# Hybrid recurrent and attention block with a routed sixteen-expert feed-forward layer

A Trainium2 kernel in Tile, and a series of changes to it. Each change is traced through the code, then its result is given.

The kernel mixes 256 tokens (two tiles of 128) through recurrent and attention heads, adds the output projection to `x2`, and routes every token to experts in four groups. The loop over 16 experts gathers up to 64 tokens per expert by one-hot matmuls, streams gate and up weights into the PSUM tiles `ga` and `up`, and adds every expert's scattered result but the last's to `acc` one iteration later. The last expert is handled in four blocks of 512 columns: `spread` adds a block to `acc`, sums its squares into `fs` and forms `y`, and a final scale by `rf` precedes the stores. The PSUM pool of this phase fills eight banks: two one-bank "pt" slots, two two-bank "two" slots, and one bank each for `ga` and `up`. Dependencies between tile accesses become semaphore waits, except between two TensorE instructions, which get queue order only; `mmo` and `transpose` keep their program order on TensorE, and a `tc.If` branch runs the experts again and adds to `acc` when one has more than 64 tokens.

## The inputs

The reference program's inputs, by name, type and shape:

~~~text
x: float32 [1, 256, 2048]
norm_mix_g: float32 [1, 2048]
w_in: float32 [1, 2048, 7168]
hgrn_lb_logits: float32 [2, 1024]
hgrn_out_norm_g: float32 [1, 128]
w_out: float32 [1, 2048, 2048]
norm_ffn_g: float32 [1, 2048]
w_group_router: float32 [1, 2048, 4]
b_group_router: float32 [1, 4]
w_expert_router: float32 [1, 4, 2048, 4]
b_expert_router: float32 [1, 4, 4]
w_gate: float32 [1, 16, 2048, 1024]
w_up: float32 [1, 16, 2048, 1024]
w_down: float32 [1, 16, 1024, 2048]
final_norm_g: float32 [2048]
~~~

## The kernel

This version passes the check below. Parts that the changes do not touch are left out, as marked.

~~~python
from collections import deque
from contextlib import ExitStack, nullcontext
import concourse.bass as bass
import concourse.tile as tile
from concourse import mybir
from concourse.bass import ds
from concourse._compat import with_exitstack
F32 = mybir.dt.float32
F32R = mybir.dt.float32r
BF16 = mybir.dt.bfloat16
I32 = mybir.dt.int32
U8 = mybir.dt.uint8
AF = mybir.ActivationFunctionType
ALU = mybir.AluOpType
AX = mybir.AxisListType
PSUM = bass.MemoryType.PSUM
P = 128
T = 256
NT = 2
D = 2048
NC = D // P
H = 8
DH = 128
NG = 4
NE = 16
DE = 1024
CAP = 64
EPS = 1e-6
SCALE = DH ** -0.5
FAR = 1000.0
LEVELS = (1, 2, 4, 8, 16, 32, 64)
# ... lines 32 to 39 left out
):
    nc = tc.nc
    mm = nc.tensor.matmul
    V = nc.vector
    S = nc.scalar
    cst = ctx.enter_context(tc.tile_pool(name="cst", bufs=1, side="left"))
    xpool = ctx.enter_context(tc.tile_pool(name="xpool", bufs=1, side="left"))
    cm = tc.alloc_tile_pool(name="cm", bufs=1, side="right")
    arena = ctx.enter_context(tc.tile_pool(name="arena", bufs=1, side="left"))
    pm = tc.alloc_tile_pool(name="pm", bufs=1, space=PSUM)
    def single(s, shape, dtype=F32, name="ar"):
        return arena.tile(shape, dtype, name=name, tag=f"s{s}")
    def double(d, shape, dtype=F32, name="ar"):
        return arena.tile(shape, dtype, name=name, tag=f"d{d}")
    shared = {k: double(k, [P, 2, 2048], name=f"sh{k}") for k in (1, 2, 3, 8)}
    def half(s):
        if s == 0:
            return single(0, [P, 2048], name="sg")
        return shared[s[0]][:, s[1]]
    def pair(s):
        t = half(s).rearrange("p (a b) -> p a b", a=2)
        return t[:, 0], t[:, 1]
    def pbig():
        return pm.tile([P, 1024], F32, name="pp", tag="pp", bufs=2)
    def psmall():
        return pm.tile([P, 512], F32, name="pw", tag="pw", bufs=3)
# ... lines 66 to 79 left out
    lastraw = None
    def issue_raw(i, hs=None):
        nonlocal lastraw
        if i < len(wseq):
            src, c, k, col = wseq[i]
            w = 2048 // k
            raw = half((8, i % 2)).rearrange("p (k w) -> p k w", k=k)
            for h in hs or ((0, k),):
                lastraw = nc.sync.dma_start(
                    out=raw[:, h[0]:h[1]], in_=src[:, c + h[0]:c + h[1], col:col + w]).ins
            raws[i] = raw
    X = xpool.tile([P, NT, D], F32, name="X")
    xv = x[0].rearrange("(n p) d -> p n d", p=P)
    grow = cm.tile([16, P], F32, name="grow")
    S.dma_start(out=grow, in_=norm_mix_g.rearrange("o (c p) -> (o c) p", p=P))
    rows = cm.tile([32, P], F32, name="rows")
    frow = cst.tile([16, P], F32, name="frow")
    def load_x(a, b):
        nc.sync.dma_start(out=X[:, :, a:b], in_=xv[:, :, a:b])
# ... lines 99 to 102 left out
    def more_raw(a, b):
        nc.sync.dma_start(out=first_raw[:, a:b], in_=src0[:, c0_ + a:c0_ + b, col0_:col0_ + 512])
# ... lines 105 to 114 left out
    gfe = cst.tile([P, NC], F32, name="gfe")
    ident = cst.tile([P, P], F32, name="ident")
# ... lines 117 to 119 left out
    ones_f = cm.tile([P, 1], F32, name="ones_f")
    nc.gpsimd.memset(ones_f, 1.0)
    masks = {}
    for m in LEVELS[:5]:
        nb = 64 // m
        mf = cm.tile([P, nb, m], F32, name="mf", tag="mf", bufs=2)
# ... lines 126 to 130 left out
        mk = cm.tile([P, nb, m], U8, name=f"mask{m}")
        nc.gpsimd.tensor_copy(mk, mf)
        masks[m] = mk
    dist0 = cm.tile([P, P], F32, name="dist0")
    dist1 = cm.tile([P, T], F32, name="dist1")
# ... lines 136 to 141 left out
    slot = cst.tile([P, P], F32, name="slot")
    nc.gpsimd.iota(slot.rearrange("p (a s) -> p a s", a=2), pattern=[[0, 2], [1, CAP]],
                   base=-int(FAR), channel_multiplier=0, allow_small_or_imprecise_dtypes=True)
    before = cst.tile([P, P], BF16, name="before")
# ... lines 146 to 148 left out
    ones = cst.tile([P, P], BF16, name="ones")
    nc.gpsimd.memset(ones, 1.0)
    fold = cst.tile([P, 20], F32, name="fold")
# ... lines 152 to 155 left out
    trif = cst.tile([P, 4, 4], F32, name="trif")
# ... lines 157 to 159 left out
    tri = cst.tile([P, 4, 4], U8, name="tri")
    nc.gpsimd.tensor_copy(tri, trif)
    ssq = cst.tile([P, NT, 5], F32, name="ssq")
    small8 = cst.tile([P, 8], F32, name="small8")
    rf = small8[:, 0:2]
    nc.gpsimd.memset(rf, 1.0)
    rin = cm.tile([P, NT], F32, name="rin")
    def rstd(dst, src, width):
        V.tensor_scalar(dst, src, 1.0 / width, EPS, ALU.mult, ALU.add)
        V.reciprocal(dst, dst)
        S.activation(dst, dst, AF.Sqrt)
# ... lines 171 to 175 left out
    cols = cst.tile([P, 48], F32, name="cols")
    gmix = cols[:, 0:16]
    gffn = cols[:, 16:32]
    def columns(dst, src, k):
        pc = psmall()
        nc.tensor.transpose(pc[:, :k], src, ident[:k, :k])
        return V.tensor_copy(dst, pc[:, :k])
    wps = psmall()
    def warm(k):
        for i in range(k):
            tc.keep_in_program_order(mm(wps[:, 0:P], ident, ident, start=True, stop=True))
# ... lines 187 to 190 left out
    def step(k=1):
        while k and bgq:
            try:
                next(bgq[0])
                k -= 1
            except StopIteration:
                bgq.popleft()
    def drain():
        while bgq:
            step()
# ... lines 201 to 205 left out
    NEARLY = len(early_loads)
# ... lines 207 to 209 left out
    def source(idx, a, b):
        e, kind, i = pieces[idx]
        if kind < 2:
            return (w_gate, w_up)[kind][0, e].rearrange("(b p q) f -> p b q f", p=P, q=4)[
                :, i, a:b, :]
        return w_down[0, e].rearrange("(z p j) d -> p z j d", p=P, j=4)[
            :, i // 2, i % 2 * 2 + a:i % 2 * 2 + b, :]
# ... lines 217 to 248 left out
    def units():
# ... lines 250 to 253 left out
        for hf in range(2):
# ... lines 255 to 275 left out
            yield t[:, 0], t[:, 1]
    def proj_t(hook=None):
        pp = pbig()
        def put(*a, **kw):
            r = mm(*a, **kw)
            if hook:
                tc.keep_in_program_order(r)
# ... lines 283 to 331 left out
    rd = cm.tile([P, 2, T], F32, name="rd")
    rB = rd[:, 0]
    dg = rd[:, 1].rearrange("p (n t) -> p n t", n=NT)
    lb = cm.tile([P, H], F32, name="lb")
    lbc = cm.tile([P, H], F32, name="lbc")
    gno = cm.tile([P, DH], F32, name="gno")
    bias = cst.tile([P, 20], F32, name="bias")
    wr = cm.tile([P, NC, 32], F32, name="wr")
    nc.gpsimd.memset(wr, 0.0)
    gfr = cm.tile([P, NC], F32, name="gfr")
    def early():
        for i in range(4):
            for n in range(NT):
                with tc.issue_after(h_last[0]):
                    jk = cst.tile([P, 512], BF16, name="jk", tag="jk", bufs=1)
# ... lines 347 to 358 left out
        lbm = cm.tile([P, H], F32, name="lbm")
        lbe = cm.tile([P, 2, H], F32, name="lbe")
# ... lines 361 to 370 left out
    def later_load(dst, src):
        small.append(lambda: nc.sync.dma_start(out=dst, in_=src))
# ... lines 373 to 386 left out
    def hgrn(f, k, q, AT, sc, later):
# ... lines 388 to 397 left out
        G = f
        go = 0
        for m in LEVELS:
# ... lines 401 to 421 left out
            if m < 64:
# ... lines 423 to 426 left out
                G = G2
# ... lines 428 to 447 left out
        os_ = cm.tile([P, NT, 4], F32, name="os", tag="os", bufs=2)
        for n in range(NT):
# ... lines 450 to 456 left out
            for h in range(4):
                jk = cm.tile([P, DH], BF16, name="jko", tag="jko", bufs=2)
# ... lines 459 to 480 left out
    def attention(g, qT, kT, s1, sc, later):
# ... lines 482 to 498 left out
        mx = cm.tile([P, 8], F32, name="mx", tag="mx", bufs=2)
        sm = cm.tile([P, 8], F32, name="sm", tag="sm", bufs=2)
        V.tensor_reduce(mx[:, 0:4], s0, AX.X, ALU.max)
        V.tensor_reduce(mx[:, 4:8], s1, AX.X, ALU.max)
        V.tensor_scalar(mx, mx, -SCALE, None, ALU.mult)
        for n, s in ((0, s0), (1, s1)):
            for h in range(4):
                i = 4 * n + h
                S.activation(s[:, h], s[:, h], AF.Exp, bias=mx[:, i:i + 1], scale=SCALE,
                             accum_out=sm[:, i:i + 1])
        yield
        V.reciprocal(sm, sm)
        for n, s in ((0, s0), (1, s1)):
            for h in range(4):
                i = 4 * n + h
                V.tensor_scalar(s[:, h], s[:, h], sm[:, i:i + 1], None, ALU.mult)
        yield
        while "vA" not in later:
            yield
        vA = later["vA"]
        for h2 in range(2):
            po = psmall().rearrange("p (h t) -> p h t", h=2)
            for k in range(2):
                h = 2 * h2 + k
                pT = sc[:, 512 + 384 * h:896 + 384 * h].rearrange("p (b t) -> p b t", b=3)
                pa = psmall().rearrange("p (b t) -> p b t", b=4)
                nc.tensor.transpose(pa[:, 0], s0[:, h], ident)
                nc.tensor.transpose(pa[:, 1], s1[:, h, 0:P], ident)
                nc.tensor.transpose(pa[:, 2], s1[:, h, P:T], ident)
                S.activation(pT, pa[:, 0:3], AF.Copy)
                yield
                hs = slice(h * DH, (h + 1) * DH)
                mm(po[:, k], vA[:, 0, hs], pT[:, 0:2].rearrange("p b t -> p (b t)"),
                   start=k == 0, stop=False, skip_group_check=True)
                mm(po[:, k, P:T], vA[:, 1, hs], pT[:, 2], start=False, stop=k == 1,
                   skip_group_check=True)
            cs = slice(4 * g + 2 * h2, 4 * g + 2 * h2 + 2)
            S.activation(oTh[0][:, cs], po, AF.Copy)
            V.tensor_tensor(oTl[0][:, cs], po, oTh[0][:, cs].bitcast(F32), ALU.subtract)
            yield
    def heads(t):
        return t.rearrange("p (h t) -> p h t", h=4)
    def tiles(t):
        return t.rearrange("p (n f) -> p n f", n=NT)
    def att_block(g, a, hook=None):
        later = {}
        kT, qT = map(heads, pair(a[0]))
# ... lines 546 to 553 left out
        V.tensor_tensor(qT, ps, rBh, ALU.mult)
        bgq.append(attention(g, qT, kT, s1, half(a[2]), later))
        ps = proj_n(hTh, hTl)
        for n in range(NT):
            S.activation(vA[:, n], ps[:, n], AF.Copy, scale=rin[:, n:n + 1])
        later["vA"] = vA
    def rec_block(g, a):
# ... lines 561 to 565 left out
        for h in range(4):
            hh = 4 * g + h
            V.tensor_scalar(f[:, h], f[:, h], lbc[:, hh:hh + 1], lb[:, hh:hh + 1],
                            ALU.mult, ALU.add)
        V.tensor_scalar(k, f, -1.0, 1.0, ALU.mult, ALU.add)
        ps = proj_t()
        q, qs = map(heads, pair(a[1]))
# ... lines 573 to 576 left out
        AT = AT.rearrange("p (h n t) -> p h n t", h=4, n=NT)
        vv = tiles(vv)
        o, sg = pair(a[3])
        later["o_"] = o.rearrange("p (n h e) -> p n h e", n=NT, h=4)
        bgq.append(hgrn(f, k, q, AT, half(a[4]), later))
        ps = proj_n(hTh, hTl)
        for n in range(NT):
            S.activation(vv[:, n], ps[:, n], AF.Copy, scale=rin[:, n:n + 1])
        later["vv"] = vv
        ps = proj_n(hTh, hTl)
        sg = tiles(sg)
        for n in range(NT):
            S.activation(sg[:, n], ps[:, n], AF.Sigmoid, scale=rin[:, n:n + 1])
            V.scalar_tensor_tensor(sg[:, n], ps[:, n], rin[:, n:n + 1], sg[:, n],
                                   ALU.mult, ALU.mult)
# ... lines 592 to 597 left out
    pl = pm.tile([64, T], F32, name="pl")
    x2 = X
    def mmo(*a, **k):
        tc.keep_in_program_order(mm(*a, **k))
    def transpose(dst, src):
        tc.keep_in_program_order(nc.tensor.transpose(dst, src, ident))
    plt = [None]
    sq4 = small8[:, 4:6]
    def out_block(b, col, w, pp, last):
        bs = slice(col, col + w)
        for n in range(NT):
            V.tensor_tensor(x2[:, n, bs], x2[:, n, bs], pp[:, n], ALU.add)
            if last:
                jk = cst.tile([P, 512], BF16, name="jk", tag="jk", bufs=1)
                S.activation(jk[:, 0:w], x2[:, n, bs], AF.Square, accum_out=ssq[:, n, b:b + 1])
        yield
        if not last:
            return
        k = w // P
        for j in range(0, k, 2):
            xT = xTs[xi[0] % 2]
            xi[0] += 1
            xj = x2[:, :, bs].rearrange("p n (q j) -> p n j q", j=k)
            if b == 4:
                for n in range(NT):
# ... lines 623 to 626 left out
                for n in range(NT):
                    for i in range(2):
                        mmo(plt[0][:, n], xT[:, i, n * P:(n + 1) * P],
                            wr[:, col // P + j + i, 0:20], start=False, stop=i == 1,
                            skip_group_check=True)
                return
            pt = psmall().rearrange("p (j t) -> p j t", j=2)
            for i in range(2):
                for n in range(NT):
                    nc.tensor.transpose(pt[:, i, n * P:(n + 1) * P], xj[:, n, j + i], ident)
            V.tensor_copy(xT, pt)
            yield
            for i in range(2):
# ... lines 640 to 642 left out
        if b == 3:
            V.tensor_reduce(sq4, ssq[:, :, 0:4], AX.X, ALU.add)
            V.tensor_scalar(sq4, sq4, EPS * D, None, ALU.add)
            lt = dist1[0:64]
            V.tensor_copy(lt, pl)
            plt[0] = psmall()[:, :40].rearrange("p (n e) -> p n e", n=NT)
            for n in range(NT):
                mm(plt[0][:, n], lt[:, n * P:(n + 1) * P], fold[0:64], start=n == 0, stop=False,
                   skip_group_check=True)
            yield
    xTs = [cm.tile([P, 2, T], F32, name="xT"), rd]
    xi = [0]
    for hf, blocks in ((0, half0), (1, half1)):
        for b, (col, w) in enumerate(blocks):
            pp = proj_n(oTh, oTl, 8 * hf, 8 * hf + 8, w)
            bgq.append(out_block(b, col, w, pp, hf == 1))
        if hf == 0:
            tc.keep_in_program_order(S.activation(rf[:, 0:1], rf[:, 0:1], AF.Sqrt))
    drain()
    while nxt < NEARLY:
        load()
    busy = pbig()
    def keep_busy(k, ps, lhs, rhs):
        for i in range(k):
            mmo(ps[0:lhs.shape[1], 0:P], lhs, rhs, start=True, stop=True)
    keep_busy(3, busy, ident, ident)
    r2 = small8[:, 2:4]
    V.tensor_tensor(r2, sq4, ssq[:, :, 4], ALU.add)
    V.reciprocal(r2, r2)
    S.activation(r2, r2, AF.Sqrt, scale=float(D))
    Z = cst.tile([P, 5, NT, 4], F32, name="Z")
    for n in range(NT):
        V.scalar_tensor_tensor(Z[:, :, n], plt[0][:, n].rearrange("p (g e) -> p g e", g=5),
                               r2[:, n:n + 1], bias.rearrange("p (g e) -> p g e", g=5),
                               ALU.mult, ALU.add)
    Zf = Z.rearrange("p g n e -> p (g n) e")
    ma = cst.tile([P, 10], F32, name="ma")
    vm = cst.tile([P, 10], F32, name="vm")
    tmp = cst.tile([P, 10, 4], F32, name="tmp")
    rank = cst.tile([P, 10, 4], F32, name="rank")
    M2 = cst.tile([P, 8, 4], F32, name="M2")
    E2 = cst.tile([P, 8, 4], F32, name="E2")
    G1 = cst.tile([P, 8], F32, name="G1")
    G1n = G1.rearrange("p (g n) -> p n g", n=NT)
    keep_busy(6, busy, Z.rearrange("p g n e -> p (g n e)"), ident)
    wins = dist1[:, 0:160].rearrange("p (a b c) -> p a b c", a=10, b=4)
    ties = xTs[0].rearrange("p j t -> p (j t)")[:, 0:160].rearrange("p (a b c) -> p a b c", a=10, b=4)
# ... lines 690 to 692 left out
    V.copy_predicated(wins, tri.unsqueeze(1).to_broadcast([P, 10, 4, 4]), ties)
    V.tensor_reduce(rank, wins, AX.X, ALU.add)
    V.tensor_scalar(G1n, rank[:, 8:10], 0.0, None, ALU.is_equal)
    gm = G1.rearrange("p (g n) -> p g n", n=NT).unsqueeze(3).to_broadcast([P, 4, NT, 4])
    selb = cst.tile([P, 4, NT, 4], BF16, name="selb")
    V.scalar_tensor_tensor(selb.rearrange("p g n e -> p (g n) e"), rank[:, 0:8], 2.0,
                           G1.unsqueeze(2).to_broadcast([P, 8, 4]), ALU.is_lt, ALU.mult)
    pr = psmall()[:, :48].rearrange("p (a g e) -> p a g e", a=3, g=4)
    mmo(pr[:, 0], before, selb[:, :, 0], start=True, stop=True)
    mmo(pr[:, 1], ones, selb[:, :, 0], start=True, stop=False)
    mmo(pr[:, 1], before, selb[:, :, 1], start=False, stop=True)
    mmo(pr[:, 2], ones, selb[:, :, 0], start=True, stop=False)
    mmo(pr[:, 2], ones, selb[:, :, 1], start=False, stop=True)
    keep_busy(3, busy, ident, ident)
    rk = cst.tile([P, NT, 4, 4], F32, name="rk")
    for n in range(NT):
        V.scalar_tensor_tensor(rk[:, n], selb[:, :, n], -FAR, pr[:, n], ALU.mult, ALU.add)
    rk4 = rk
    rk = rk.rearrange("p n g e -> p n (g e)")
    cmax = cst.tile([P, 1], F32, name="cmax")
    gs = small8[:, 4:6]
    fac = cst.tile([P, 8], F32, name="fac")
    comb = cst.tile([P, 4, NT, 4], F32, name="comb")
    over = cst.tile([P, NT, 4, 4], F32, name="over")
    cmaxi = cst.tile([1, 1], I32, name="cmaxi")
    def cmax_of_ranks():
        with tc.issue_after(pg_last[0]):
            V.tensor_reduce(cmax, prc, AX.X, ALU.max)
            V.tensor_copy(cmaxi, cmax[:1])
    def weights_of_routes():
        V.tensor_reduce(ma, Zf, AX.X, ALU.max)
        V.tensor_scalar(M2, rank[:, 0:8], 2.0, None, ALU.is_lt)
        V.tensor_tensor(Zf, Zf, ma.unsqueeze(2).to_broadcast([P, 10, 4]), ALU.subtract)
        S.activation(Zf, Zf, AF.Exp)
        V.tensor_tensor(E2, Zf[:, 0:8], M2, ALU.mult)
        V.tensor_reduce(fac, E2, AX.X, ALU.add)
        V.reciprocal(fac, fac)
        V.tensor_reduce(gs, Zf[:, 8:10], AX.X, ALU.add)
        V.reciprocal(gs, gs)
        V.tensor_tensor(tmp[:, 8:10], Zf[:, 8:10], G1n, ALU.mult)
        V.tensor_reduce(vm[:, 8:10], tmp[:, 8:10], AX.X, ALU.max)
        V.tensor_tensor(gs, gs, vm[:, 8:10], ALU.mult)
        facv = fac.rearrange("p (g n) -> p g n", g=4)
# ... lines 736 to 741 left out
    prc = tmp.rearrange("p a e -> p (a e)")[:, 0:16]
    S.activation(prc, pr[:, 2].rearrange("p g e -> p (g e)"), AF.Copy)
    cm.release()
    pm.release()
    mp = tc.alloc_tile_pool(name="mp", bufs=1, side="right")
    pq = tc.alloc_tile_pool(name="pq", bufs=1, space=PSUM)
    def advance():
        if nxt < len(loads):
            load()
    def piece(e, kind, i):
        return loaded.pop((e * 3 + kind) * 4 + i)
    def pscr():
        return pq.tile([P, 512], F32, name="pt", tag="pt", bufs=2)
    def ptwo(name):
        return pq.tile([P, 2, 512], F32, name=name, tag="two", bufs=2)
    pg_last = [None]
    xg_made = []
    def gather_matrix(e):
        pg = mp.tile([P, NT, CAP], F32, name="pg")
        for n in range(NT):
            pg_last[0] = V.tensor_scalar(pg[:, n], slot[:, :CAP], rk[:, n, e:e + 1],
                                         r2[:, n:n + 1], ALU.is_equal, ALU.mult).ins
        return pg
    def gather(pg):
        xn = mp.tile([P, 2, 512], F32, name="xn")
        for j in range(2):
            ps = pscr()
            for n in range(NT):
                for z in range(2):
                    b = 2 * j + z
                    mmo(ps[64 * z:64 * z + 64], pg[:, n], x2[:, n, b * 512:(b + 1) * 512],
                        start=n == 0, stop=n == 1)
            S.activation(xn[:, j], ps, AF.Copy)
        return xn
    def turn(xn):
        xg = mp.tile([P, NC, CAP], F32, name="xg")
        for j in range(2):
            pt = pscr().rearrange("p (q z s) -> p q z s", q=4, z=2)
            xq = xn[:, j].rearrange("s (p q) -> s q p", q=4)
            for q in range(4):
                transpose(pt[:, q].rearrange("p z s -> p (z s)"), xq[:, q])
            for z in range(2):
                c0 = (2 * j + z) * 4
                V.tensor_tensor(xg[:, c0:c0 + 4], pt[:, :, z],
                                gfe[:, c0:c0 + 4].unsqueeze(2).to_broadcast([P, 4, CAP]),
                                ALU.mult)
        return xg
    def gather_turned(xg, pg, b, q0, q1, pt):
        xb = x2[:, :, b * 512:(b + 1) * 512].rearrange("t n (p q) -> t n q p", q=4)
        for q in range(q0, q1):
            for n in range(NT):
                mmo(pt[:, q], xb[:, n, q], pg[:, n], start=n == 0, stop=n == 1)
        if q1 == 4:
            xg_made.append(V.tensor_tensor(
                xg[:, 4 * b:4 * b + 4], pt,
                gfe[:, 4 * b:4 * b + 4].unsqueeze(2).to_broadcast([P, 4, CAP]), ALU.mult).ins)
    def scatter_matrix(e):
        pcm = mp.tile([P, NT, P], F32, name="pcm")
        for n in range(NT):
            V.tensor_scalar(pcm[:, n], slot, rk[:, n, e:e + 1], comb[:, e // 4, n, e % 4:e % 4 + 1],
                            ALU.is_equal, ALU.mult)
        pt = pscr().rearrange("p (n s) -> p n s", n=4)
        for n in range(NT):
            transpose(pt[:, n], pcm[:, n])
        pT = mp.tile([P, NT, P], F32, name="pT")
        V.tensor_copy(pT, pt[:, 0:2])
        return pT
    acc = [None, None]
    def scatter(e, pT, osb):
        for j in range(2):
            for n in range(NT):
                ps = ptwo("psc")
                for z in range(2):
                    lo = 64 * z
                    mmo(ps[:, z], pT[lo:lo + 64, n], osb[lo:lo + 64, j], start=True, stop=True)
                bs = slice(j * 1024, (j + 1) * 1024)
                V.tensor_tensor(acc[n][:, bs], x2[:, n, bs] if e == 0 else acc[n][:, bs],
                                ps.rearrange("p z f -> p (z f)"), ALU.add)
    def stream(ps, xg, e, kind):
        for i in range(4):
            for h, wt in enumerate(piece(e, kind, i)):
                for k in range(2):
                    c = 4 * i + 2 * h + k
                    for z in range(2):
                        o = k * 1024 + z * 512
                        mmo(ps[64 * z:64 * z + 64], xg[:, c], wt[:, o:o + 512],
                            start=c == 0, stop=c == NC - 1)
                if (e, kind, i) == (0, 0, 0):
# ... lines 830 to 832 left out
            yield i
    out_v = out[0].rearrange("(n p) d -> p n d", p=P)
    fs = cst.tile([P, NT, 4], F32, name="fs")
    def final_gain():
        gf = single(1, [P, D], name="gf")
        for q in range(4):
            ps = pscr().rearrange("p (c f) -> p c f", c=4)
            for c in range(4):
                mmo(ps[:, c], ident[0:16, 4 * q + c:4 * q + c + 1].to_broadcast([16, P]), frow,
                   start=True, stop=True)
            S.activation(gf[:, q * 512:(q + 1) * 512], ps.rearrange("p c f -> p (c f)"), AF.Copy)
        return gf
    pg = gather_matrix(0)
    cmax_of_ranks()
    xg = mp.tile([P, NC, CAP], F32, name="xg")
    def pturn():
        return pscr()[:, 0:256].rearrange("p (q s) -> p q s", q=4)
    gather_turned(xg, pg, 0, 0, 4, pturn())
    pt1 = pturn()
    gather_turned(xg, pg, 1, 0, 2, pt1)
    pend = None
    work = None
    for e in range(NE):
        ga = pq.tile([P, 512], F32, name="ga")
        up = pq.tile([P, 512], F32, name="up")
        for i in stream(ga, xg, e, 0):
            if e == 0 and i == 0:
                gather_turned(xg, pg, 1, 2, 4, pt1)
                gather_turned(xg, pg, 2, 0, 4, pturn())
                with tc.issue_after(xg_made[0]):
                    weights_of_routes()
            if e == 0 and i == 1:
                gather_turned(xg, pg, 3, 0, 4, pturn())
            if i == 0 and pend is not None:
                if e == 1:
                    acc[1] = single(0, [P, D], name="acc1")
                scatter(*pend)
            if i == 2 and e == 6:
                gf = final_gain()
        for i in stream(up, xg, e, 1):
            if i == 1:
                pT = scatter_matrix(e)
                pg = gather_matrix(e + 1) if e + 1 < NE else None
        if e == 0:
            rest = double(6, [P, 2, D], name="rest")
            acc[0] = rest[:, 0]
            work = rest[:, 1]
            osb = work[:, 0:1024].rearrange("p (j f) -> p j f", j=2)
            hid = work[:, 1024:1536]
            hT = work[:, 1536:2048].rearrange("p (j s) -> p j s", j=4)
        silu = S.activation(hid, ga, AF.Silu).ins
        if e == NE - 1:
            with tc.issue_after(silu):
                S.activation(rf[:, 0:1], rf[:, 0:1], AF.Sqrt)
        V.tensor_tensor(hid, hid, up, ALU.mult)
        if 0 < e < NE - 1:
            xn = gather(pg)
        pt = pscr().rearrange("p (j s) -> p j s", j=4)
        for j in range(4):
            transpose(pt[:, j], hid.rearrange("s (p j) -> s j p", j=4)[:, j])
        V.tensor_copy(hT, pt)
        if 0 < e < NE - 1:
            xg = turn(xn)
        pd = ptwo("pd")
        if e < NE - 1:
            for i in range(4):
                for h, wt in enumerate(piece(e, 2, i)):
                    z, j = i // 2, i % 2 * 2 + h
                    for blk in range(4):
                        lo = 64 * (blk % 2)
                        mmo(pd[lo:lo + 64, blk // 2], hT[:, j, z * 64:z * 64 + 64],
                            wt[:, blk * 512:(blk + 1) * 512], start=i + h == 0, stop=i + h == 4)
                if (e, i) != (0, 3):
                    advance()
            S.activation(osb, pd, AF.Copy)
            pend = (e, pT, osb)
        if e == 0:
            xg = turn(gather(pg))
    osl = osb.rearrange("p j (k f) -> p (j k) f", k=2)
    yt = double(late_loads[-9][1], [P, NT, D], name="y")
    y = [yt[:, n] for n in range(NT)]
    def spread(b):
        bs = slice(b * 512, (b + 1) * 512)
        pz = ptwo("pz")
        for n in range(NT):
            for z in range(2):
                mmo(pz[:, z, n * 256:(n + 1) * 256], pT[64 * z:64 * z + 64, n],
                    osl[64 * z:64 * z + 64, b], start=True, stop=True)
        for n in range(NT):
            V.tensor_tensor(acc[n][:, bs].rearrange("p (z f) -> p z f", z=2),
                            acc[n][:, bs].rearrange("p (z f) -> p z f", z=2),
                            pz[:, :, n * 256:(n + 1) * 256], ALU.add)
        for n in range(NT):
            jk = cst.tile([P, 512], BF16, name="jk", tag="jk", bufs=1)
            S.activation(jk, acc[n][:, bs], AF.Square, accum_out=fs[:, n, b:b + 1])
            (V if b == 3 else nc.gpsimd).tensor_tensor(y[n][:, bs], acc[n][:, bs], gf[:, bs],
                                                       ALU.mult)
    for b in range(4):
        for hf, wt in enumerate(piece(NE - 1, 2, b)):
            wt = wt.rearrange("p (c f) -> p c f", c=4)
            for j in range(4):
                for z in range(2):
                    mmo(pd[64 * z:64 * z + 64, b % 2, 0:256], hT[:, j, hf * 64:hf * 64 + 64],
                        wt[:, j, z * 256:(z + 1) * 256], start=hf == 0 and j == 0,
                        stop=hf == 1 and j == 3)
            if hf == 0 and b > 0:
                spread(b - 1)
        S.activation(osl[:, b], pd[:, b % 2, 0:256], AF.Copy)
    spread(3)
    V.tensor_reduce(rf, fs, AX.X, ALU.add)
    rstd(rf, rf, D)
    for hf in range(2):
        hs = slice(hf * 1024, (hf + 1) * 1024)
        V.tensor_scalar(y[0][:, hs], y[0][:, hs], rf[:, 0:1], None, ALU.mult)
        S.activation(y[1][:, hs], y[1][:, hs], AF.Copy, scale=rf[:, 1:2])
        for n in range(NT):
            nc.sync.dma_start(out=out_v[:, n, hs], in_=y[n][:, hs])
    pq.release()
    mp.release()
    overv = over.rearrange("p n g e -> p n (g e)")
    nover = nc.values_load(cmaxi[:1, :1], min_val=0, max_val=T)
    with tc.If(nover > CAP):
        with tc.tile_pool(name="ovp", bufs=1, space=PSUM) as ovp:
            free = [d for d in ring if d != late_loads[-9][1]]
            h2 = double(free.pop(), [P, NC, T], name="h2T")
            oc = small8[:, 6:8]
            xss = double(free.pop(), [P, NT, D], name="xs")
            for n in range(NT):
                xs = xss[:, n]
                V.tensor_scalar(xs, x2[:, n], r2[:, n:n + 1], None, ALU.mult)
                for c in range(NC):
                    pt = ovp.tile([P, P], F32, name="pt", tag="pt", bufs=2)
                    nc.tensor.transpose(pt, xs[:, c * P:(c + 1) * P], ident)
                    V.tensor_scalar(h2[:, c, n * P:(n + 1) * P], pt,
                                    gffn[:, c:c + 1], None, ALU.mult)
            hb = double(free.pop(), [P, 2, 2048], name="hb")
            hTo = hb[:, 0].rearrange("p (c t) -> p c t", c=8)
            hd = hb[:, 1, 0:1024].rearrange("p (n f) -> p n f", n=NT)
            wtt = [double(free.pop(), [P, 2, 4, 512], name="wto") for _ in range(2)]
            wts = [wtt[i // 2][:, i % 2] for i in range(4)]
            yot = double(free.pop(), [P, NT, D], name="yo")
            yo = [yot[:, n] for n in range(NT)]
            with tc.For_i(0, NE, 1) as e:
                wi = 0
                def rows4(src, c, c0):
                    nonlocal wi
                    wt = wts[wi % 4]
                    wi += 1
                    nc.sync.dma_start(out=wt, in_=src[0, ds(e, 1), c * P:(c + 4) * P,
                                                      c0:c0 + 512].rearrange(
                        "o (c p) f -> p (o c) f", p=P))
                    return wt
                V.tensor_copy(oc, overv[:, :, ds(e, 1)].rearrange("p n o -> p (n o)"))
                for fb in range(2):
                    for kind, src in ((0, w_gate), (1, w_up)):
                        ps = ovp.tile([P, NT, 512], F32, name="ps", tag="ps", bufs=2)
                        for c in range(0, NC, 4):
                            wt = rows4(src, c, fb * 512)
                            for k in range(4):
                                for n in range(NT):
                                    mm(ps[:, n], h2[:, c + k, n * P:(n + 1) * P],
                                       wt[:, k], start=c + k == 0, stop=c + k == NC - 1)
                        if kind == 0:
                            S.activation(hd, ps, AF.Silu)
                        else:
                            V.tensor_tensor(hd, hd, ps, ALU.mult)
                    for j in range(4):
                        for n in range(NT):
                            pt = ovp.tile([P, P], F32, name="pt", tag="pt", bufs=2)
                            nc.tensor.transpose(pt, hd[:, n, j * P:(j + 1) * P], ident)
                            V.tensor_copy(hTo[:, 4 * fb + j, n * P:(n + 1) * P], pt)
                for b in range(4):
                    ps = ovp.tile([P, NT, 512], F32, name="ps", tag="ps", bufs=2)
# ... lines 1006 to 1011 left out
                    for n in range(NT):
                        bs = slice(b * 512, (b + 1) * 512)
                        V.scalar_tensor_tensor(acc[n][:, bs], ps[:, n], oc[:, n:n + 1],
                                               acc[n][:, bs], ALU.mult, ALU.add)
            for n in range(NT):
                S.activation(yo[n], acc[n], AF.Square, accum_out=rf[:, n:n + 1])
                rstd(rf[:, n:n + 1], rf[:, n:n + 1], D)
                V.scalar_tensor_tensor(yo[n], acc[n], rf[:, n:n + 1], gf, ALU.mult, ALU.mult)
                nc.sync.dma_start(out=out_v[:, n], in_=yo[n])
_INS = ['x', 'norm_mix_g', 'w_in', 'hgrn_lb_logits', 'hgrn_out_norm_g', 'w_out', 'norm_ffn_g',
        'w_group_router', 'b_group_router', 'w_expert_router', 'b_expert_router',
        'w_gate', 'w_up', 'w_down', 'final_norm_g']
_OUTS = [((1, 256, 2048), 'float32')]
def kernel(**inputs):
# ... lines 1026 to 1029 left out
    from concourse.bass_utils import run_bass_kernel_spmd as _run
    nc = _bacc.Bacc("TRN2", target_bir_lowering=False, num_devices=1)
    arrays, args = {}, []
    for name in _INS:
        a = _np.ascontiguousarray(inputs[name])
        arrays[f"in_{name}_dram"] = a
        args.append(nc.dram_tensor(f"in_{name}_dram", a.shape, _mybir.dt.from_np(a.dtype),
                                   kind="ExternalInput").ap())
    for i, (shape, dtype) in enumerate(_OUTS):
        dt = _mybir.dt.from_np(_np.dtype(dtype))
        args.append(nc.dram_tensor(f"out_{i}_dram", shape, dt, kind="ExternalOutput").ap())
# ... lines 1041 to 1043 left out
    got = tuple(r.results[0][f"out_{i}_dram"] for i in range(len(_OUTS)))
    return got[0]
~~~

## The check

Each version is built for the chip and then run in the instruction-level simulator with its race detector on. The run must end, and the outputs must be finite and agree with the reference within bounds. A version can fail by a data race (a PSUM bank conflict among them), a semaphore race, a deadlock, NaN or inf, wrong values, a read of memory that it has not written, or a refusal by the build. The simulator fills memory that was never written with NaN and refuses most reads of bytes that still belong to an earlier tile. Tile gives a tile its slot at its first write; tiles of one tag take their slots in the order in which the code first writes them, while other ready work may be reordered; a deadlock over slots is found when the kernel is built.

## Change 1, to the kernel above

~~~diff
--- before.py
+++ after.py
@@ -885,16 +885,24 @@
             with tc.issue_after(silu):
                 S.activation(rf[:, 0:1], rf[:, 0:1], AF.Sqrt)
         V.tensor_tensor(hid, hid, up, ALU.mult)
+        if e == NE - 1:
+            part0 = pscr().rearrange("p (n f) -> p n f", n=NT)
+            part = [[part0[:, 0], part0[:, 1]], [pscr()[:, 0:256], ptwo("part")[:, 0, 0:256]]]
+            for n in range(NT):
+                for z in range(2):
+                    lo = 1536 + z * 256
+                    mmo(part[z][n], ident, acc[n][:, lo:lo + 256], start=z == 1 or n == 0,
+                        stop=False, skip_group_check=True)
         if 0 < e < NE - 1:
             xn = gather(pg)
-        pt = pscr().rearrange("p (j s) -> p j s", j=4)
+        pt = (pscr() if e < NE - 1 else ptwo("pt")[:, 0]).rearrange("p (j s) -> p j s", j=4)
         for j in range(4):
             transpose(pt[:, j], hid.rearrange("s (p j) -> s j p", j=4)[:, j])
         V.tensor_copy(hT, pt)
         if 0 < e < NE - 1:
             xg = turn(xn)
-        pd = ptwo("pd")
         if e < NE - 1:
+            pd = ptwo("pd")
             for i in range(4):
                 for h, wt in enumerate(piece(e, 2, i)):
                     z, j = i // 2, i % 2 * 2 + h
@@ -911,42 +919,71 @@
     osl = osb.rearrange("p j (k f) -> p (j k) f", k=2)
     yt = double(late_loads[-9][1], [P, NT, D], name="y")
     y = [yt[:, n] for n in range(NT)]
+    def halves(t, b):
+        return t[:, b * 512:(b + 1) * 512].rearrange("p (z f) -> p z f", z=2)
     def spread(b):
         bs = slice(b * 512, (b + 1) * 512)
+        if b == 3:
+            for n in range(NT):
+                for z in range(2):
+                    mmo(part[z][n], pT[64 * z:64 * z + 64, n], osl[64 * z:64 * z + 64, b],
+                        start=False, stop=z == 1 or n == 1, skip_group_check=True)
+            return
         pz = ptwo("pz")
         for n in range(NT):
             for z in range(2):
                 mmo(pz[:, z, n * 256:(n + 1) * 256], pT[64 * z:64 * z + 64, n],
                     osl[64 * z:64 * z + 64, b], start=True, stop=True)
         for n in range(NT):
-            V.tensor_tensor(acc[n][:, bs].rearrange("p (z f) -> p z f", z=2),
-                            acc[n][:, bs].rearrange("p (z f) -> p z f", z=2),
+            V.tensor_tensor(halves(acc[n], b), halves(acc[n], b),
                             pz[:, :, n * 256:(n + 1) * 256], ALU.add)
         for n in range(NT):
             jk = cst.tile([P, 512], BF16, name="jk", tag="jk", bufs=1)
             S.activation(jk, acc[n][:, bs], AF.Square, accum_out=fs[:, n, b:b + 1])
-            (V if b == 3 else nc.gpsimd).tensor_tensor(y[n][:, bs], acc[n][:, bs], gf[:, bs],
-                                                       ALU.mult)
+            nc.gpsimd.tensor_tensor(y[n][:, bs], acc[n][:, bs], gf[:, bs], ALU.mult)
     for b in range(4):
+        po = pq.tile([P, 512], F32, name="up" if b % 2 else "ga")[:, 0:256]
         for hf, wt in enumerate(piece(NE - 1, 2, b)):
             wt = wt.rearrange("p (c f) -> p c f", c=4)
             for j in range(4):
                 for z in range(2):
-                    mmo(pd[64 * z:64 * z + 64, b % 2, 0:256], hT[:, j, hf * 64:hf * 64 + 64],
+                    mmo(po[64 * z:64 * z + 64], hT[:, j, hf * 64:hf * 64 + 64],
                         wt[:, j, z * 256:(z + 1) * 256], start=hf == 0 and j == 0,
                         stop=hf == 1 and j == 3)
             if hf == 0 and b > 0:
                 spread(b - 1)
-        S.activation(osl[:, b], pd[:, b % 2, 0:256], AF.Copy)
+        S.activation(osl[:, b], po, AF.Copy)
+    rs = small8[:, 6:8]
+    V.tensor_reduce(rf, fs[:, :, 0:3], AX.X, ALU.add)
+    V.tensor_scalar(rf, rf, EPS * D, None, ALU.add)
     spread(3)
-    V.tensor_reduce(rf, fs, AX.X, ALU.add)
-    rstd(rf, rf, D)
-    for hf in range(2):
-        hs = slice(hf * 1024, (hf + 1) * 1024)
-        V.tensor_scalar(y[0][:, hs], y[0][:, hs], rf[:, 0:1], None, ALU.mult)
-        S.activation(y[1][:, hs], y[1][:, hs], AF.Copy, scale=rf[:, 1:2])
-        for n in range(NT):
-            nc.sync.dma_start(out=out_v[:, n, hs], in_=y[n][:, hs])
+    jk = cst.tile([P, 512], BF16, name="jk", tag="jk", bufs=1)
+    low = [a[:, 1536:1792] for a in acc], [a[:, 1536:1792] for a in y]
+    high = [a[:, 1792:2048] for a in acc], [a[:, 1792:2048] for a in y]
+    for n in range(NT):
+        S.activation(jk[:, 0:256], part[0][n], AF.Square, accum_out=fs[:, n, 3:4])
+    for n in range(NT):
+        V.tensor_copy(high[0][n], part[1][n])
+        V.scalar_tensor_tensor(high[1][n], part[1][n], 1.0, high[0][n], ALU.mult, ALU.mult,
+                               accum_out=rs[:, n:n + 1])
+    V.tensor_tensor(rf, rf, rs, ALU.add)
+    V.tensor_tensor(rf, rf, fs[:, :, 3], ALU.add)
+    V.reciprocal(rf, rf)
+    S.activation(rf, rf, AF.Sqrt, scale=float(D))
+    V.tensor_scalar(y[0][:, 0:1024], y[0][:, 0:1024], rf[:, 0:1], None, ALU.mult)
+    nc.sync.dma_start(out=out_v[:, 0, 0:1024], in_=y[0][:, 0:1024])
+    keep = tc.keep_in_program_order
+    keep(S.activation(y[1][:, 0:1024], y[1][:, 0:1024], AF.Copy, scale=rf[:, 1:2]))
+    keep(S.dma_start(out=out_v[:, 1, 0:1024], in_=y[1][:, 0:1024]))
+    V.tensor_scalar(y[0][:, 1024:1536], y[0][:, 1024:1536], rf[:, 0:1], None, ALU.mult)
+    keep(S.activation(y[1][:, 1024:1536], y[1][:, 1024:1536], AF.Copy, scale=rf[:, 1:2]))
+    for n in range(NT):
+        for z, half in enumerate((low, high)):
+            V.scalar_tensor_tensor(half[1][n], part[z][n], rf[:, n:n + 1],
+                                   gf[:, 1536 + 256 * z:1792 + 256 * z], ALU.mult, ALU.mult)
+        (nc.sync, S)[n].dma_start(out=out_v[:, n, 1024:], in_=y[n][:, 1024:])
+    for n in range(NT):
+        V.tensor_copy(low[0][n], part[0][n])
     pq.release()
     mp.release()
     overv = over.rearrange("p n g e -> p n (g e)")
~~~

The last expert's final 512 columns of acc are now seeded into PSUM tiles part by ident matmuls, its down-projection uses the ga and up tags, and the final normalization reads part directly. Two things are to be checked: whether every later "two" and "pt" tile gets a slot while part stays live, and whether start flags leave each seed in part intact until spread(3) adds to it.

At `e == NE - 1` the two "pt" slots go to `part0` and to the `pscr()` behind `part[1][0]`, and `ptwo("part")` takes one of the two "two" slots. No `pscr()` follows: `gather` and `turn` run only for `e < NE - 1`, and `pt` is `ptwo("pt")[:, 0]`. The other "two" slot serves `pt`, then `pz` for b = 0, 1, 2. VectorE frees it each time, by `V.tensor_copy(hT, pt)` or the two adds into `acc`, and these wait for no later matmul. Every tile gets its slot.

The seeds lie in three banks. The Trainium skill's page "PSUM — Partial Sum Buffer" says a start clears the written-bits of its whole bank on the 32-partition quadrants that it writes, and a matmul without one overwrites clear elements and adds to set ones. `part0` starts once, at n = 0; n = 1 finds columns 256 to 511 clear and overwrites them. The other two banks start once each.

`spread(3)` uses `start=False` throughout, so it adds to all four seeds. `part0` receives only z = 0 products and the other two banks only z = 1 products, so no bank mixes the two row tiles.

Verdict: it passes the check.

Result: the version passed the check.

## Change 2, on top of change 1

~~~diff
--- before.py
+++ after.py
@@ -919,6 +919,12 @@
     osl = osb.rearrange("p j (k f) -> p (j k) f", k=2)
     yt = double(late_loads[-9][1], [P, NT, D], name="y")
     y = [yt[:, n] for n in range(NT)]
+    part = [pscr().rearrange("p (n f) -> p n f", n=NT) for z in range(2)]
+    for z in range(2):
+        for n in range(NT):
+            lo = 1536 + z * 256
+            mmo(part[z][:, n], ident, acc[n][:, lo:lo + 256], start=n == 0, stop=False,
+                skip_group_check=True)
     def halves(t, b):
         return t[:, b * 512:(b + 1) * 512].rearrange("p (z f) -> p z f", z=2)
     def spread(b):
@@ -926,8 +932,8 @@
         if b == 3:
             for n in range(NT):
                 for z in range(2):
-                    mmo(part[z][n], pT[64 * z:64 * z + 64, n], osl[64 * z:64 * z + 64, b],
-                        start=False, stop=z == 1 or n == 1, skip_group_check=True)
+                    mmo(part[z][:, n], pT[64 * z:64 * z + 64, n], osl[64 * z:64 * z + 64, b],
+                        start=False, stop=n == 1, skip_group_check=True)
             return
         pz = ptwo("pz")
         for n in range(NT):
@@ -961,10 +967,10 @@
     low = [a[:, 1536:1792] for a in acc], [a[:, 1536:1792] for a in y]
     high = [a[:, 1792:2048] for a in acc], [a[:, 1792:2048] for a in y]
     for n in range(NT):
-        S.activation(jk[:, 0:256], part[0][n], AF.Square, accum_out=fs[:, n, 3:4])
+        S.activation(jk[:, 0:256], part[0][:, n], AF.Square, accum_out=fs[:, n, 3:4])
     for n in range(NT):
-        V.tensor_copy(high[0][n], part[1][n])
-        V.scalar_tensor_tensor(high[1][n], part[1][n], 1.0, high[0][n], ALU.mult, ALU.mult,
+        V.tensor_copy(high[0][n], part[1][:, n])
+        V.scalar_tensor_tensor(high[1][n], part[1][:, n], 1.0, high[0][n], ALU.mult, ALU.mult,
                                accum_out=rs[:, n:n + 1])
     V.tensor_tensor(rf, rf, rs, ALU.add)
     V.tensor_tensor(rf, rf, fs[:, :, 3], ALU.add)
@@ -972,18 +978,17 @@
     S.activation(rf, rf, AF.Sqrt, scale=float(D))
     V.tensor_scalar(y[0][:, 0:1024], y[0][:, 0:1024], rf[:, 0:1], None, ALU.mult)
     nc.sync.dma_start(out=out_v[:, 0, 0:1024], in_=y[0][:, 0:1024])
-    keep = tc.keep_in_program_order
-    keep(S.activation(y[1][:, 0:1024], y[1][:, 0:1024], AF.Copy, scale=rf[:, 1:2]))
-    keep(S.dma_start(out=out_v[:, 1, 0:1024], in_=y[1][:, 0:1024]))
+    S.activation(y[1][:, 0:1024], y[1][:, 0:1024], AF.Copy, scale=rf[:, 1:2])
+    S.dma_start(out=out_v[:, 1, 0:1024], in_=y[1][:, 0:1024])
     V.tensor_scalar(y[0][:, 1024:1536], y[0][:, 1024:1536], rf[:, 0:1], None, ALU.mult)
-    keep(S.activation(y[1][:, 1024:1536], y[1][:, 1024:1536], AF.Copy, scale=rf[:, 1:2]))
+    S.activation(y[1][:, 1024:1536], y[1][:, 1024:1536], AF.Copy, scale=rf[:, 1:2])
     for n in range(NT):
         for z, half in enumerate((low, high)):
-            V.scalar_tensor_tensor(half[1][n], part[z][n], rf[:, n:n + 1],
+            V.scalar_tensor_tensor(half[1][n], part[z][:, n], rf[:, n:n + 1],
                                    gf[:, 1536 + 256 * z:1792 + 256 * z], ALU.mult, ALU.mult)
         (nc.sync, S)[n].dma_start(out=out_v[:, n, 1024:], in_=y[n][:, 1024:])
     for n in range(NT):
-        V.tensor_copy(low[0][n], part[0][n])
+        V.tensor_copy(low[0][n], part[0][:, n])
     pq.release()
     mp.release()
     overv = over.rearrange("p n g e -> p n (g e)")
~~~

A second seeding of part, as two pscr() tiles indexed by column half and token tile, is added after the expert loop; the earlier seeding stays, and the keep calls go. Two things are to be checked: whether the earlier part tiles give up their "pt" slots before the new ones are first written, and whether one start per bank preserves both seeds in each part tile.

The old `part` tiles have four accessors in all, the seeding matmuls at `e == NE - 1`. After the loop `part` is bound anew, and `spread` and the closing code index `part[z][:, n]`, which are the new tiles. A slot is released once all accessors of its tile are done. Here they are `mmo` calls, which stand before the new seeds in TensorE's program order and wait for nothing after them. The last `pt` is a "two" tile, so the two new "pt" tiles inherit the two released slots.

Each new tile is one bank of two 256-column areas. The seed for n = 0 has `start=True` and clears the bank's written-bits; the seed for n = 1 has `start=False`, meets clear bits in columns 256 to 511 and overwrites them. Both seeds stand. `spread(3)` then adds to bank z twice, each time from `pT[64 * z:64 * z + 64, n]`, one row tile per bank.

Without `keep`, the ScalarE copies and stores of `y[1]` are still ordered by the bytes they write and read.

Verdict: it passes the check.

Result: the version passed the check.

## Change 3, on top of change 2

~~~diff
--- before.py
+++ after.py
@@ -885,17 +885,9 @@
             with tc.issue_after(silu):
                 S.activation(rf[:, 0:1], rf[:, 0:1], AF.Sqrt)
         V.tensor_tensor(hid, hid, up, ALU.mult)
-        if e == NE - 1:
-            part0 = pscr().rearrange("p (n f) -> p n f", n=NT)
-            part = [[part0[:, 0], part0[:, 1]], [pscr()[:, 0:256], ptwo("part")[:, 0, 0:256]]]
-            for n in range(NT):
-                for z in range(2):
-                    lo = 1536 + z * 256
-                    mmo(part[z][n], ident, acc[n][:, lo:lo + 256], start=z == 1 or n == 0,
-                        stop=False, skip_group_check=True)
         if 0 < e < NE - 1:
             xn = gather(pg)
-        pt = (pscr() if e < NE - 1 else ptwo("pt")[:, 0]).rearrange("p (j s) -> p j s", j=4)
+        pt = pscr().rearrange("p (j s) -> p j s", j=4)
         for j in range(4):
             transpose(pt[:, j], hid.rearrange("s (p j) -> s j p", j=4)[:, j])
         V.tensor_copy(hT, pt)
@@ -983,12 +975,10 @@
     V.tensor_scalar(y[0][:, 1024:1536], y[0][:, 1024:1536], rf[:, 0:1], None, ALU.mult)
     S.activation(y[1][:, 1024:1536], y[1][:, 1024:1536], AF.Copy, scale=rf[:, 1:2])
     for n in range(NT):
-        for z, half in enumerate((low, high)):
-            V.scalar_tensor_tensor(half[1][n], part[z][:, n], rf[:, n:n + 1],
-                                   gf[:, 1536 + 256 * z:1792 + 256 * z], ALU.mult, ALU.mult)
+        V.scalar_tensor_tensor(y[n][:, 1536:], part[n], rf[:, n:n + 1], gf[:, 1536:],
+                               ALU.mult, ALU.mult)
         (nc.sync, S)[n].dma_start(out=out_v[:, n, 1024:], in_=y[n][:, 1024:])
-    for n in range(NT):
-        V.tensor_copy(low[0][n], part[0][:, n])
+    V.tensor_copy(acc[0][:, 1536:], part[0])
     pq.release()
     mp.release()
     overv = over.rearrange("p n g e -> p n (g e)")
~~~

The seeding of part inside the expert loop is removed, pt returns to pscr(), and the closing multiply and copy to acc take part[n] and part[0] as whole tiles. Two things are to be checked: whether part[n] has the shape and contents of token tile n's last 512 columns, and whether acc[0] and acc[1] both hold complete final sums for the overflow branch.

`part` is built with `for z in range(2)`, and its seeds read `lo = 1536 + z * 256`. Tile `part[0]` therefore holds columns 1536 to 1791, first for token tile 0 and then for token tile 1; `part[1]` holds columns 1792 to 2047 in the same way. `spread(3)` keeps that layout. The new multiply takes `part[n]`, 2 × 256 elements per partition, against 512 elements of `y[n][:, 1536:]`. For n = 0 the second 256 elements are token tile 1's columns 1536 to 1791, and they land in `y[0]` columns 1792 to 2047, scaled by tile 0's `rf` and the wrong part of `gf`. For n = 1, columns 1536 to 1791 receive token tile 0's columns 1792 to 2047. Two quarter-blocks of the output are wrong, and the two `dma_start` calls store them.

`V.tensor_copy(acc[0][:, 1536:], part[0])` spoils `acc[0]` alike, and `acc[1]` never gets the last expert in columns 1536 to 1791. That is a second fault; after this copy `acc` is read only inside the later `tc.If`, after `y` has been sent out.

Verdict: it gives wrong values.

Result: the version gave wrong values.

~~~text
output 0 (1, 256, 2048): relative error 5.467e-01 (under 2e-2 is asked for); farthest at (0, 52, 1818): 67.07070922851562 for -14.665060997009277
~~~

## Change 4, on top of change 2

~~~diff
--- before.py
+++ after.py
@@ -885,17 +885,9 @@
             with tc.issue_after(silu):
                 S.activation(rf[:, 0:1], rf[:, 0:1], AF.Sqrt)
         V.tensor_tensor(hid, hid, up, ALU.mult)
-        if e == NE - 1:
-            part0 = pscr().rearrange("p (n f) -> p n f", n=NT)
-            part = [[part0[:, 0], part0[:, 1]], [pscr()[:, 0:256], ptwo("part")[:, 0, 0:256]]]
-            for n in range(NT):
-                for z in range(2):
-                    lo = 1536 + z * 256
-                    mmo(part[z][n], ident, acc[n][:, lo:lo + 256], start=z == 1 or n == 0,
-                        stop=False, skip_group_check=True)
         if 0 < e < NE - 1:
             xn = gather(pg)
-        pt = (pscr() if e < NE - 1 else ptwo("pt")[:, 0]).rearrange("p (j s) -> p j s", j=4)
+        pt = pscr().rearrange("p (j s) -> p j s", j=4)
         for j in range(4):
             transpose(pt[:, j], hid.rearrange("s (p j) -> s j p", j=4)[:, j])
         V.tensor_copy(hT, pt)
@@ -919,21 +911,18 @@
     osl = osb.rearrange("p j (k f) -> p (j k) f", k=2)
     yt = double(late_loads[-9][1], [P, NT, D], name="y")
     y = [yt[:, n] for n in range(NT)]
-    part = [pscr().rearrange("p (n f) -> p n f", n=NT) for z in range(2)]
-    for z in range(2):
-        for n in range(NT):
-            lo = 1536 + z * 256
-            mmo(part[z][:, n], ident, acc[n][:, lo:lo + 256], start=n == 0, stop=False,
-                skip_group_check=True)
+    part = [pscr(), pscr()]
+    for n in range(NT):
+        mmo(part[n], ident, acc[n][:, 1536:2048], start=True, stop=False, skip_group_check=True)
     def halves(t, b):
         return t[:, b * 512:(b + 1) * 512].rearrange("p (z f) -> p z f", z=2)
     def spread(b):
         bs = slice(b * 512, (b + 1) * 512)
         if b == 3:
-            for n in range(NT):
-                for z in range(2):
-                    mmo(part[z][:, n], pT[64 * z:64 * z + 64, n], osl[64 * z:64 * z + 64, b],
-                        start=False, stop=n == 1, skip_group_check=True)
+            for i in range(4):
+                n, z = (i + i // 2) % 2, i % 2
+                mmo(part[n][:, z * 256:(z + 1) * 256], pT[64 * z:64 * z + 64, n],
+                    osl[64 * z:64 * z + 64, b], start=False, stop=i > 1, skip_group_check=True)
             return
         pz = ptwo("pz")
         for n in range(NT):
@@ -959,20 +948,14 @@
             if hf == 0 and b > 0:
                 spread(b - 1)
         S.activation(osl[:, b], po, AF.Copy)
-    rs = small8[:, 6:8]
     V.tensor_reduce(rf, fs[:, :, 0:3], AX.X, ALU.add)
     V.tensor_scalar(rf, rf, EPS * D, None, ALU.add)
     spread(3)
     jk = cst.tile([P, 512], BF16, name="jk", tag="jk", bufs=1)
-    low = [a[:, 1536:1792] for a in acc], [a[:, 1536:1792] for a in y]
-    high = [a[:, 1792:2048] for a in acc], [a[:, 1792:2048] for a in y]
-    for n in range(NT):
-        S.activation(jk[:, 0:256], part[0][:, n], AF.Square, accum_out=fs[:, n, 3:4])
-    for n in range(NT):
-        V.tensor_copy(high[0][n], part[1][:, n])
-        V.scalar_tensor_tensor(high[1][n], part[1][:, n], 1.0, high[0][n], ALU.mult, ALU.mult,
-                               accum_out=rs[:, n:n + 1])
-    V.tensor_tensor(rf, rf, rs, ALU.add)
+    S.activation(jk, part[0], AF.Square, accum_out=fs[:, 0, 3:4])
+    V.tensor_copy(acc[1][:, 1536:], part[1])
+    V.scalar_tensor_tensor(y[1][:, 1536:], part[1], 1.0, acc[1][:, 1536:], ALU.mult, ALU.mult,
+                           accum_out=fs[:, 1, 3:4])
     V.tensor_tensor(rf, rf, fs[:, :, 3], ALU.add)
     V.reciprocal(rf, rf)
     S.activation(rf, rf, AF.Sqrt, scale=float(D))
@@ -983,12 +966,10 @@
     V.tensor_scalar(y[0][:, 1024:1536], y[0][:, 1024:1536], rf[:, 0:1], None, ALU.mult)
     S.activation(y[1][:, 1024:1536], y[1][:, 1024:1536], AF.Copy, scale=rf[:, 1:2])
     for n in range(NT):
-        for z, half in enumerate((low, high)):
-            V.scalar_tensor_tensor(half[1][n], part[z][:, n], rf[:, n:n + 1],
-                                   gf[:, 1536 + 256 * z:1792 + 256 * z], ALU.mult, ALU.mult)
+        V.scalar_tensor_tensor(y[n][:, 1536:], part[n], rf[:, n:n + 1], gf[:, 1536:],
+                               ALU.mult, ALU.mult)
         (nc.sync, S)[n].dma_start(out=out_v[:, n, 1024:], in_=y[n][:, 1024:])
-    for n in range(NT):
-        V.tensor_copy(low[0][n], part[0][:, n])
+    V.tensor_copy(acc[0][:, 1536:], part[0])
     pq.release()
     mp.release()
     overv = over.rearrange("p n g e -> p n (g e)")
~~~

The in-loop seeding is removed, part becomes one full-bank tile per token tile, spread(3) visits its four blocks in a new order, and the closing squares, multiplies and copies use 512-column operands. Two things are to be checked: whether the n, z formula adds each block exactly once onto its seed in part, and whether fs[:, :, 3] and both acc tiles receive the complete last-block results.

For i = 0, 1, 2, 3 the formula gives (n, z) = (0, 0), (1, 1), (1, 0), (0, 1). Each of the four blocks occurs once, and its target `part[n][:, z * 256:(z + 1) * 256]` matches the seed's 512 columns of token tile n, written by one matmul with `start=True`. The arithmetic of the blocks is right.

`fs[:, 0, 3:4]` comes from the Square over all of `part[0]`, and `fs[:, 1, 3:4]` from the product over `part[1]`. The copies cover columns 1536 to 2047 of both `acc` tiles, so these too are complete on paper.

The banks decide. Each `part[n]` is one bank, and both z blocks now go into it. At i = 1 the stationary operand is `pT[64:128, 1]`, at i = 2 it is `pT[0:64, 1]`: row tiles 64 and 0, both writing all 128 partitions of `part[1]`'s bank. `mmo` fixes program order only, and no semaphore wait stands between the two. By the Trainium skill's page "PSUM — Partial Sum Buffer", two row tiles of one tiling mode writing one bank and quadrant collide, with an error at four or more columns; here there are 256.

Verdict: it fails with a data race.

Result: the version failed with a data race.

~~~text
PsumBankConflict: PSUM bank conflict (core 0): PE WRITE(pt_7045) and the earlier PE WRITE(pt_7045) both use PSUM bank 1, partitions 0-31, and nothing orders them: the earlier instruction is PE instruction #4998 and engine PE is only synchronized with PE instructions through #4996. PSUM collision: two Tensor Engine matmuls from different row tiles (stationary operands at SBUF partitions 64 and 0, tiling mode 64x128) write the same PSUM bank quadrant (partitions 0-127 and 0-127) without ordering. The PE array runs different row tiles of one tiling mode concurrently; on trn2 this is NRT error 1004 (PSUM_COLLISION) at 4 or more fp32 columns per matmul and silently wrong sums at 1-2 columns. Order the two with a semaphore wait, or put them on different banks. (neuron-cc's scheduler fences such pairs, in a pass concourse does not run; Tile serializes the accesses to each PSUM bank.)
[cut]
~~~

## Change 5, to the kernel above

~~~diff
--- before.py
+++ after.py
@@ -885,16 +885,24 @@
             with tc.issue_after(silu):
                 S.activation(rf[:, 0:1], rf[:, 0:1], AF.Sqrt)
         V.tensor_tensor(hid, hid, up, ALU.mult)
+        if e == NE - 1:
+            part0 = pscr().rearrange("p (n f) -> p n f", n=NT)
+            part = [[part0[:, 0], part0[:, 1]], [pscr()[:, 0:256], ptwo("part")[:, 0, 0:256]]]
+            for n in range(NT):
+                for z in range(2):
+                    lo = 1536 + z * 256
+                    mmo(part[z][n], ident, acc[n][:, lo:lo + 256], start=z == 1 or n == 0,
+                        stop=False, skip_group_check=True)
         if 0 < e < NE - 1:
             xn = gather(pg)
-        pt = pscr().rearrange("p (j s) -> p j s", j=4)
+        pt = (pscr() if e < NE - 1 else ptwo("pt")[:, 0]).rearrange("p (j s) -> p j s", j=4)
         for j in range(4):
             transpose(pt[:, j], hid.rearrange("s (p j) -> s j p", j=4)[:, j])
         V.tensor_copy(hT, pt)
         if 0 < e < NE - 1:
             xg = turn(xn)
-        pd = ptwo("pd")
         if e < NE - 1:
+            pd = ptwo("pd")
             for i in range(4):
                 for h, wt in enumerate(piece(e, 2, i)):
                     z, j = i // 2, i % 2 * 2 + h
@@ -911,28 +919,35 @@
     osl = osb.rearrange("p j (k f) -> p (j k) f", k=2)
     yt = double(late_loads[-9][1], [P, NT, D], name="y")
     y = [yt[:, n] for n in range(NT)]
+    def halves(t, b):
+        return t[:, b * 512:(b + 1) * 512].rearrange("p (z f) -> p z f", z=2)
     def spread(b):
         bs = slice(b * 512, (b + 1) * 512)
+        if b == 3:
+            for n in range(NT):
+                for z in range(2):
+                    mmo(part[z][n], pT[64 * z:64 * z + 64, n], osl[64 * z:64 * z + 64, b],
+                        start=False, stop=z == 1 or n == 1, skip_group_check=True)
+            return
         pz = ptwo("pz")
         for n in range(NT):
             for z in range(2):
                 mmo(pz[:, z, n * 256:(n + 1) * 256], pT[64 * z:64 * z + 64, n],
                     osl[64 * z:64 * z + 64, b], start=True, stop=True)
         for n in range(NT):
-            V.tensor_tensor(acc[n][:, bs].rearrange("p (z f) -> p z f", z=2),
-                            acc[n][:, bs].rearrange("p (z f) -> p z f", z=2),
+            V.tensor_tensor(halves(acc[n], b), halves(acc[n], b),
                             pz[:, :, n * 256:(n + 1) * 256], ALU.add)
         for n in range(NT):
             jk = cst.tile([P, 512], BF16, name="jk", tag="jk", bufs=1)
             S.activation(jk, acc[n][:, bs], AF.Square, accum_out=fs[:, n, b:b + 1])
-            (V if b == 3 else nc.gpsimd).tensor_tensor(y[n][:, bs], acc[n][:, bs], gf[:, bs],
-                                                       ALU.mult)
+            nc.gpsimd.tensor_tensor(y[n][:, bs], acc[n][:, bs], gf[:, bs], ALU.mult)
     for b in range(4):
+        po = pq.tile([P, 512], F32, name="up" if b % 2 else "ga")[:, 0:256]
         for hf, wt in enumerate(piece(NE - 1, 2, b)):
             wt = wt.rearrange("p (c f) -> p c f", c=4)
             for j in range(4):
                 for z in range(2):
-                    mmo(pd[64 * z:64 * z + 64, b % 2, 0:256], hT[:, j, hf * 64:hf * 64 + 64],
+                    mmo(po[64 * z:64 * z + 64], hT[:, j, hf * 64:hf * 64 + 64],
                         wt[:, j, z * 256:(z + 1) * 256], start=hf == 0 and j == 0,
                         stop=hf == 1 and j == 3)
             if hf == 0 and b > 0:
~~~

The last expert's down-projection now writes po tiles under the ga and up tags, part is seeded from acc, and spread(3) accumulates into part and returns; the code after those matmuls stays. Two things are to be checked: whether the pd that S.activation copies into osl[:, b] holds this block's product, and whether fs[:, n, 3:4] and y's last 512 columns are written before they are read.

`pd = ptwo("pd")` now stands under `if e < NE - 1:`, so after the loop `pd` is expert 14's tile. The last expert's matmuls write `po`, which no line reads, while `S.activation(osl[:, b], pd[:, b % 2, 0:256], AF.Copy)` is unchanged. `osl` therefore receives expert 14's sums in place of expert 15's. Those bytes are written, so this fault gives wrong numbers, which only the comparison after the run can show.

`fs[:, n, b:b + 1]` is written by the Square activation in `spread`. For b = 3 the function returns before that line, so only columns 0, 1 and 2 of `fs` are filled; the tile comes from `cst` with no memset. After `spread(3)`, `V.tensor_reduce(rf, fs, AX.X, ALU.add)` reads all four columns for both n, and column 3 is unwritten memory. The check refuses this read.

The multiply into `y[n][:, 1536:2048]` is skipped by the same return. The scaling that would read those columns uses `rf`, so it comes after the reduce, and the read of `fs` is met first.

Verdict: it reads memory that it has not written, or goes out of bounds.

Result: the version read memory that it had not written, or went out of bounds.

~~~text
RuntimeError: Attempt to read data for sbuf tensor fs_4050 (id: 171) accessed memory that's partially uninitialized
~~~
